# A change to a kernel

A Trainium2 kernel in raw Bass. Each change is traced through the code before it is run; then its result is given, and at the end why.

## The inputs

From the reference program:

~~~python
D_MODEL = 1024
BATCH = 1
SEQ = 256
DEPTH = 1
DEC_BATCH = 1
DEC_SEQ = 1024
PAST_LEN = 512
GRID_W = 64
HEAD_DIM = 128
N_HEADS = D_MODEL // HEAD_DIM
N_KV_HEADS = N_HEADS // 4
Q_BLOCK = 128
ROPE_THETA = 10000.0
ATTN_W = N_HEADS * HEAD_DIM
KV_W = N_KV_HEADS * HEAD_DIM
POOL_WINDOWS = (2, 4, 8, 16)
POOL_GROUPS = len(POOL_WINDOWS)
POOL_W = D_MODEL // 2
POOL_GC = POOL_W // POOL_GROUPS
IN_W = ATTN_W + 2 * KV_W + POOL_W + 2 * D_MODEL
N_EXP_GROUPS = 4
EXP_PER_GROUP = 4
N_EXPERTS = N_EXP_GROUPS * EXP_PER_GROUP
TOP_K = 2
D_EXPERT = 256
EPS = 1e-6
kernel_name = "hybrid_diffusion_prefix_gqa_pool_hiermoe_step"
_drawn_inputs = setup_inputs
def setup_inputs(seed: int = 0) -> dict:
    key = jax.random.key(seed)
    ks = jax.random.split(key, 26)
    f32 = jnp.float32
    nrm = lambda k, shape, s: jax.random.normal(k, shape, f32) * s
    return {
        'x_prompt': nrm(ks[0], (BATCH, SEQ, D_MODEL), 1.0),
        'x_sample': nrm(ks[1], (DEC_BATCH, DEC_SEQ, D_MODEL), 1.0),
        'cache_k': nrm(ks[2], (DEC_BATCH, DEPTH, PAST_LEN, N_KV_HEADS, HEAD_DIM), 1.0),
        'cache_v': nrm(ks[3], (DEC_BATCH, DEPTH, PAST_LEN, N_KV_HEADS, HEAD_DIM), 1.0),
        'c': nrm(ks[4], (DEC_BATCH, D_MODEL), 1.0),
        'c_ctx': nrm(ks[5], (D_MODEL,), 1.0),
        'norm1_g': 1.0 + nrm(ks[6], (DEPTH, D_MODEL), 0.02),
        'norm2_g': 1.0 + nrm(ks[7], (DEPTH, D_MODEL), 0.02),
        'w_ada': nrm(ks[8], (DEPTH, D_MODEL, 6 * D_MODEL), 0.5 * D_MODEL ** -0.5),
        'b_ada': nrm(ks[9], (DEPTH, 6 * D_MODEL), 0.02),
        'w_in': nrm(ks[10], (DEPTH, D_MODEL, IN_W), D_MODEL ** -0.5),
        'q_norm_g': 1.0 + nrm(ks[11], (DEPTH, HEAD_DIM), 0.02),
        'k_norm_g': 1.0 + nrm(ks[12], (DEPTH, HEAD_DIM), 0.02),
        'w_pool': nrm(ks[13], (DEPTH, POOL_GROUPS, POOL_GC, POOL_GC), POOL_GC ** -0.5),
        'pool_scale': 1.0 + nrm(ks[14], (DEPTH, POOL_W), 0.02),
        'w_branch_a': nrm(ks[15], (DEPTH, ATTN_W, D_MODEL), ATTN_W ** -0.5),
        'w_branch_b': nrm(ks[16], (DEPTH, POOL_W, D_MODEL), POOL_W ** -0.5),
        'w_out': nrm(ks[17], (DEPTH, D_MODEL, D_MODEL), D_MODEL ** -0.5),
        'w_router_group': nrm(ks[18], (DEPTH, D_MODEL, N_EXP_GROUPS), D_MODEL ** -0.5),
        'w_router_expert': nrm(ks[19], (DEPTH, D_MODEL, N_EXPERTS), D_MODEL ** -0.5),
        'w_exp_gate': nrm(ks[20], (DEPTH, N_EXPERTS, D_MODEL, D_EXPERT), D_MODEL ** -0.5),
        'w_exp_up': nrm(ks[21], (DEPTH, N_EXPERTS, D_MODEL, D_EXPERT), D_MODEL ** -0.5),
        'w_exp_down': nrm(ks[22], (DEPTH, N_EXPERTS, D_EXPERT, D_MODEL), D_EXPERT ** -0.5),
        'final_norm_g': 1.0 + nrm(ks[23], (D_MODEL,), 0.02),
    }
def setup_inputs(seed=0):
    import zlib
    import numpy as np
    out = dict(_drawn_inputs(seed))
    spreads = {}
    factors = {'cache_k': 8.0,
     'cache_v': 8.0,
     'norm1_g': 2.887,
     'norm2_g': 5.567,
     'q_norm_g': 8.0,
     'k_norm_g': 3.092,
     'pool_scale': 8.0,
     'final_norm_g': 2.902}
    for name, (base, spread) in spreads.items():
        noise = np.random.default_rng([zlib.crc32(name.encode()), seed]).standard_normal(out[name].shape)
        drawn = base * np.exp(spread * noise) if base else spread * noise
        out[name] = __import__('jax').numpy.asarray(drawn.astype(out[name].dtype))
    for name, factor in factors.items():
        out[name] = (out[name] * factor).astype(out[name].dtype)
    return out
~~~

## The kernel

This version passes the check below. Parts that the changes do not touch are left out, as marked.

~~~python
from collections import namedtuple
from contextlib import ExitStack
import numpy as np
import concourse.bass as bass
from concourse import mybir
ALU = mybir.AluOpType
ACT = mybir.ActivationFunctionType
AX = mybir.AxisListType
F32 = mybir.dt.float32
F32R = mybir.dt.float32r
I32 = mybir.dt.int32
P = 128
# ... lines 13 to 19 left out
GRP = HEADS // KV
# ... lines 21 to 42 left out
Unit = namedtuple("Unit", "u kv tok par keys key0")
# ... lines 44 to 46 left out
    def step(self, ins):
        ins.then_inc(self.sem, 1)
        self.n += 1
        self.eng.wait_ge(self.sem, self.extra + self.n)
# ... lines 51 to 55 left out
def build(nc, io, last_block=99):
    with ExitStack() as ctx:
# ... lines 58 to 67 left out
        psum = ctx.enter_context(nc.psum_tensor("psum", [P, 4096], F32))
# ... lines 69 to 84 left out
        q_row = [small(f"q_row{j}", [P, 2, GRP]) for j in range(2)]
# ... lines 86 to 90 left out
        rmax = small("rmax", [P, 4])
        nmax = small("nmax", [P, 2, GRP])
# ... lines 93 to 172 left out
        with nc.Block() as block:
# ... lines 174 to 258 left out
            def _(pe):
# ... lines 260 to 417 left out
                def both(*fs):
                    return lambda: [f(a) for f, a in fs]
                project(V0, 1)
                project(L0, 0, hooks={1: both((turn_v, 0), (turn_v, 1)), 2: both((short_score, 0), (turn_v, 2)), 3: both((turn_v, 3), (turn_v, 4)),
                                      4: both((turn_v, 5)), 5: both((short_score, 1), (short_turn, 0))})
                pe.wait_ge(s["s_out_a"], 1)
                pe.wait_ge(s["s_out_d"], 1)
                project(L0, 1, hooks={1: both((short_score, 2), (short_turn, 1)), 2: both((short_value, 0)), 3: both((short_value, 1)),
                                      4: both((short_score, 3), (short_turn, 2)), 6: both((short_value, 2)), 7: both((short_turn, 3), (short_value, 3))})
# ... lines 427 to 623 left out
            def _(dve):
# ... lines 625 to 640 left out
                own.step(nc.vector.reduce_sum(sel[:], ident[:].rearrange("p (j r) -> p r j", r=QUAD), AX.X))
# ... lines 642 to 797 left out
                def short_low(z):
                    dve.wait_ge(s["s_scored"], z + 1)
                    dve.wait_ge(s["s_exped"], GRP * z)
                    own.step(nc.vector.reduce_max(short_max_[:], psum[:, AUX[0]:AUX[0] + GRP * CTX].rearrange("p (g k) -> p g k", k=CTX), AX.X))
# ... lines 802 to 845 left out
        merged = at("merged", [P, KC, TOK], F32, RA)
        wo_hi = [at(f"wo_hi{k}", [P, D], F32R, RKV + 4 * k * KB) for k in range(KC)]
        WO_AT = [RKV + (32 + 4 * k) * KB for k in range(6)] + [RW, RW + 4 * KB]
        wo_raw = [at(f"wo_raw{k}", [P, D], F32, WO_AT[k]) for k in range(KC)]
        wo_lo = [at(f"wo_lo{k}", [P, D], F32R, WO_AT[k]) for k in range(KC)]
        mh = [at(f"mh{j}", [P, KC, P], F32R, A_AT[j]) for j in range(2)]
        ml = [at(f"ml{j}", [P, KC, P], F32R, A_AT[j] + 4 * KB) for j in range(2)]
        x1 = at("x1", [P, TILES, D], F32, RHL)
        gt1_row, m2_row, sh2_row = ([at(f"{n}{q}", [P, KC, P], F32, RHL + (o + 4 * q) * KB) for q in range(2)]
                                    for n, o in (("gt1_row", 40), ("m2_row", 48), ("sh2_row", 56)))
        h2 = [at(f"h2_{j}", [P, D], F32, RHL + (64 + 4 * j) * KB) for j in range(2)]
        gt2_row = [at(f"gt2_row{q}", [P, KC, P], F32, RA + (16 + 4 * q) * KB) for q in range(2)]
        x1T = at("x1T", [P, KC, P], F32, RHL + 72 * KB)
        route = at("route", [P, ROUTE_W], F32, RHL + 76 * KB)
        w_route = at("w_route", [P, KC, NR], F32, RHL + 79 * KB + 256)
        w_scaled = at("w_scaled", [P, 2, KC, NR], F32, RS)
        before_r = at("before_r", [P, P], F32R, RS + 1280)
        ones_r = at("ones_r", [P, P], F32R, RS + 1792)
        shift_logit = at("shift_logit", [P, 2, NR], F32, RS + 2304)
        logits = at("logits", [P, TILES, NR], F32, RS + 2560)
        for n in ("b_hi b_lo a_hi a_lo wo_hi wo_lo at_hi at_lo pl_hi pl_lo rows_ps rows_r rows_st mmB mmA b_out a_out a_in0 a_in1 ga_in merged last "
                  "mh ml mmO o_gated o_x1 sq rt turned x1T logit cst_ps consts wr w_scaled casts h2 h2_st0 h2_st1").split():
            s["m_" + n] = sem("b3_" + n)
        b_in = [sem(f"b3_b_in{q}") for q in range(4)]
        landed = [sem(f"b3_landed{t}") for t in range(TILES)]
        GB_IN, WO_IN = 16, 32
        X_IN = [48] * KC + [16] * (TILES - KC)
        Y_IN = [n + 16 for n in X_IN]
        loaded = [sem(f"b3_loaded{k}") for k in range(6)]
        row_in = {(n, q): loaded[2 * i + q] for i, n in enumerate(("m2", "sh2", "gt1")) for q in range(2)}
        POOL_IN = 16
        ROW_IN = {"m2": 32, "sh2": 32, "gt1": 16}
        ROW_AT = {"gt1": 2 * KC, "sh2": 3 * KC, "gt2": 5 * KC, "m2": 6 * KC}
        def row_of(name, q):
            a = 2 * ROW_AT[name]
            return io["rows"][a:a + 2 * KC, :].rearrange("(c q) n -> q c n", q=2)[q:q + 1].broadcast_to([P, KC, P])
        prob = [at(f"prob{j}", [P, GRP, LAT_KEYS], F32, RHL + 24 * j * KB) for j in range(2)]
        pT_hi = [[at(f"pT_hi{b}_{j}", [P, GRP * P], F32R, RHL + (48 + 8 * b + 4 * j) * KB) for j in range(2)] for b in range(3)]
        pT_lo = [[at(f"pT_lo{b}_{j}", [P, GRP * P], F32R, RHL + (50 + 8 * b + 4 * j) * KB) for j in range(2)] for b in range(3)]
        q_hi = [at(f"q_hi{j}", [P, GRP, P], F32R, RHL + (72 + 4 * j) * KB) for j in range(2)]
        q_lo = [at(f"q_lo{j}", [P, GRP, P], F32R, RHL + (74 + 4 * j) * KB) for j in range(2)]
        v_hi = at("v_hi", [P, KEY_TILES, KV * HD], F32R, RKV + 42 * KB)
        v_lo = at("v_lo", [P, KEY_TILES, KV * HD], F32R, RKV + 28 * KB)
        inv_row = at("inv_row", [P, GRP, P], F32, RW + 21 * KB)
        TP, PV, SPREAD = 2048, 3584, 1536
        for n in ("q_hi_r q_lo_r q_row scored neg_max exped turned0 turned1 turned2 t_hi0 t_hi1 t_hi2 t_lo0 t_lo1 t_lo2 "
                  "pv_unit pv_out dve_c fill zero v_hi v_lo inv spread row").split():
            s["a_" + n] = sem("b2_" + n)
        for n in "gate0 gate1 st".split():
            s["c_" + n] = sem("b2_late_" + n)
        def latent(u, kv):
            qt = u - 8 * kv
            return Unit(u, kv, (qt + CTX_TILES) * P, None, LAT_KEYS, CTX)
        def rows_of_q(x):
            return q_tab[:, bass.ds(x.u - 8 * x.kv + CTX_TILES, 1), x.kv, :, :].rearrange("p t c g -> p (t c) g")
        units = [latent(u, u // 8)._replace(par=u % 2) for u in range(16)]
        def uses(x, g):
            return 4 * x.u + g
        def banks_scored(x, g):
            return 12 * x.u + 3 * g
        def chunks(x, g):
            return range(3 * g, 3 * g + 3)
        def over_units(eng, prologue, step, epilogue, own=None, per=0, merge_weights=lambda: None):
            prologue()
            for kv in range(KV):
                with eng.Fori(0, 3) as i:
                    if own:
                        own.enter(i, per)
                    for r in (1, 2):
                        w, x, n = (latent(2 * i + 8 * kv + r + d, kv)._replace(par=(r + d) % 2) for d in (-1, 0, 1))
                        step(w, x, n)
                    if own:
                        own.leave(3)
                for u in ((7, 8) if kv == 0 else (15,)):
                    step(units[u - 1], units[u], units[u + 1] if u < 15 else None, second=(u == 7))
                if kv == 0:
                    merge_weights()
            epilogue(units[15])
        def first_unit(x):
            return isinstance(x.u, int) and x.u == 0
# ... lines 926 to 932 stand in the diff
        def routed(name, shape, dt=F32):
            r_at[0] += (4 * int(np.prod(shape[1:])) + 31) // 32 * 32
            return at(name, shape, dt, r_at[0] - (4 * int(np.prod(shape[1:])) + 31) // 32 * 32)
        gmax, psel, v1, v2, wexp = (routed(n, [P, TILES]) for n in ("gmax", "psel", "v1", "v2", "wexp"))
        rsub, geq, gsel = (routed(n, [P, TILES, EG]) for n in ("rsub", "geq", "gsel"))
        e_in, eeq, rest = (routed(n, [P, TILES, EPG]) for n in ("e_in", "eeq", "rest"))
        pick = [routed(f"pick{c}", [P, TILES, EPG]) for c in range(2)]
        by_expert = routed("by_expert", [P, TILES, EG, EPG])
        chosen = [routed(f"chosen{c}", [P, TILES, EPG, EG]) for c in range(2)]
        either = routed("either", [P, TILES, NE], F32R)
        place = routed("place", [P, TILES, NE])
        rsum = routed("rsum", [P, TILES])
        count = routed("count", [P, NE])
        fills = routed("fills", [P, NE, FILLS])
        n_tiles, ends, starts = (routed(n, [P, NE]) for n in ("n_tiles", "ends", "starts"))
        sums = routed("sums", [P, NE, NE])
        past = routed("past", [P, SPARE, NE])
        owner = routed("owner", [P, SPARE])
        beyond = routed("beyond", [P, TILES, NE])
        pos = routed("pos", [P, 2, TILES])
        posA, posB = (routed(n, [P, 2 * TILES]) for n in ("posA", "posB"))
        above = routed("above", [P, 2 * TILES, SLOTS])
        hotB = routed("hotB", [P, 2 * TILES, T], F32R)
        hotT = at("hotT", [P, 2 * TILES, SLOTS], F32R, RHL + 40 * KB)
        hotW = at("hotW", [P, 2 * TILES, 2, SLOTS], F32R, RHL + 45 * KB)
        w_hi_top = routed("w_hi_top", [P, 2 * TILES], F32R)
        w_lo_top = routed("w_lo_top", [P, 2 * TILES])
        id_sum = routed("id_sum", [P, SLOTS])
        trash = routed("trash", [P, SLOTS])
        assert r_at[0] <= RC
        k_at = [RHL + 57 * KB]
        def kept(name, shape, dt):
            k_at[0] += (4 * int(np.prod(shape[1:])) + 31) // 32 * 32
            return at(name, shape, dt, k_at[0] - (4 * int(np.prod(shape[1:])) + 31) // 32 * 32)
        ids = kept("ids", [P, SLOTS], I32)
        wrow = kept("wrow", [P, SPARE], I32)
        n_spare = kept("n_spare", [P, 1], I32)
        out_ids = kept("out_ids", [P, SLOTS], I32)
        w_slot = kept("w_slot", [P, SLOTS], F32)
        w_top = kept("w_top", [P, 2, TILES], F32)
        assert k_at[0] <= RHL + 60 * KB
        o = 0
        tabs = {}
        for n, w in ROUTE_TABLES:
            tabs[n] = route[:, o:o + w]
            o += w
        for n in "g_max e_sum e_dif e_w mask ranks onehot ids_ps weights_ps x_row dve_c".split():
            s["r_" + n] = sem("b4_" + n)
        gu_raw = [at(f"gu_raw{q}", [P, 2, KC, 2 * P], F32, RA + 16 * q * KB) for q in range(2)]
        gu_lo = [at(f"gu_lo{q}", [P, 2, KC, 2 * P], F32R, RA + 16 * q * KB) for q in range(2)]
        gu_hi = [at(f"gu_hi{q}", [P, 2, KC, 2 * P], F32R, RKV + 16 * q * KB) for q in range(2)]
        dn_hi = [at(f"dn_hi{q}", [P, 2, D], F32R, RKV + (32 + 8 * q) * KB) for q in range(2)]
        dn_raw = [at(f"dn_raw{q}", [P, 2, D], F32, RKV + (48 + 8 * q) * KB) for q in range(2)]
        dn_lo = [at(f"dn_lo{q}", [P, 2, D], F32R, RKV + (48 + 8 * q) * KB) for q in range(2)]
        xg = [at(f"xg{j}", [P, D], F32, RA + (32 + 4 * j) * KB) for j in range(2)]
        xT = [at(f"xT{q}", [P, KC, 4 * T], F32R, (RW + 8 * KB, RHL + 60 * KB)[q]) for q in range(2)]
        yst = [at(f"yst{j}", [P, D], F32, RHL + (40 + 4 * j) * KB) for j in range(2)]
        gu_x, gu_s = ([at(f"{n}{c}", [P, 2, 2 * T], F32, RHL + o * KB + 1728 * c) for c in range(2)] for n, o in (("gu_x", 74), ("gu_s", 48)))
        sig, hid = ([at(f"{n}{c}", [P, 2 * T], F32, RHL + o * KB + 896 * c) for c in range(2)] for n, o in (("sig", 52), ("hid", 54)))
        hid_hi = [at(f"hid_hi{q}", [P, 2, 2 * T], F32R, (RS + 2 * KB, RHL + 78 * KB)[q]) for q in range(2)]
        hid_lo = [at(f"hid_lo{q}", [P, 2, 2 * T], F32R, (RW + 22 * KB, RS)[q]) for q in range(2)]
        x_s = at("x_s", [P, KC, T], F32, RW + 8 * KB)
        sig_s, hid_s = (at(n, [P, 2, P], F32, RHL + o * KB) for n, o in (("sig_s", 48), ("hid_s", 49)))
        hidT_s = at("hidT_s", [P, 2, T], F32, RHL + 50 * KB)
        x_row = [kept(f"x_row{j}", [P, 1], I32) for j in range(2)]
        y_row = [kept(f"y_row{j}", [P, 1], I32) for j in range(2)]
        w_gu = io["w_gu"].rearrange("(e p) (c k n) -> e p c k n", p=P, k=KC, n=2 * P)
        w_dn = io["w_dn"].rearrange("(e p) (k n) -> e p k n", p=P, n=D)
        XT_PS, GU_PS, HT_PS, Y_PS = 2048, ((0, 512), (1024, 1536)), 1024, 3072
        def at_start(e, r):
            return isinstance(e, int) and e < 2 and r
        def turned_at(o):
            return psum[:, o:o + 1024].rearrange("p (b n) -> p b n", n=512)[:, :, 0:4 * T].rearrange("p b (k t) -> p b k t", t=T)
        x_turned = turned_at(XT_PS)
        for n in ("pool_c xg0 xg1 turned x_hi x_lo gu_in00 gu_in01 gu_in10 gu_in11 dn_in0 dn_in1 gu_hi gu_lo dn_hi dn_lo "
                  "gu gu_x gu_s prod sig hid hid_hi hid_lo down y y_st0 y_st1").split():
            s["e_" + n] = sem("b5_" + n)
        for n in "rows final all".split():
            s["f_" + n] = sem("b6_" + n)
        for n in "pool_c in turned xT gu sig hid_s hid hid_turned hidT down y y_st".split():
# ... lines 1013 to 1015 left out
        def over_experts(eng, step, own=None, per=0):
# ... lines 1017 to 1046 left out
        with nc.Block() as block:
# ... lines 1048 to 1154 left out
                def step(e, q):
                    if more(e, 2):
                        load_gu(e + 2, q, 0)
                        load_gu(e + 2, q, 1)
                    if later(e, 1) and more(e, 1):
                        load_dn(e + 1, 1 - q)
# ... lines 1161 to 1176 left out
            def _(pool):
                def split(x, w=None):
                    if not isinstance(x.u, int) or x.u > 1:
                        pool.wait_ge(s["a_scored"], 12 * x.u - 12)
# ... lines 1181 to 1184 left out
                    nc.gpsimd.tensor_copy(q_hi[x.par][:], q).then_inc(s["a_q_hi_r"], 1)
# ... lines 1186 to 1189 left out
                    nc.gpsimd.tensor_copy(q_row[x.par][:], rows_of_q(x)).then_inc(s["a_q_row"], 1)
                    pass_wait(pool)
                    nc.gpsimd.tensor_tensor(q_lo[x.par][:], q, q_hi[x.par][:], ALU.subtract).then_inc(s["a_q_lo_r"], 1)
                def step(w, x, n, second=False):
                    if n is not None:
                        split(n, w)
                def merge_weights():
# ... lines 1197 to 1199 left out
                over_units(pool, lambda: split(units[1]), step, lambda x: None, merge_weights=merge_weights)
# ... lines 1201 to 1220 left out
                def step(e, q):
                    if more(e, 2):
                        load_x(e + 2, 0)
                        load_x(e + 2, 1)
                    if later(e, 1):
                        add_y(e - 1, 0)
                        add_y(e - 1, 1)
# ... lines 1228 to 1257 left out
            def _(pe):
                def head(x, g):
# ... lines 1260 to 1271 left out
                    for b in range(3):
                        if b == 1 and not first_unit(x):
                            pe.wait_ge(s["a_exped"], 4 * x.u + g)
                        o = scores_at(x, g) + keys_at(g, b)
                        o = psum[:, o:o + 512]
                        k = slice(x.key0 + 512 * b, x.key0 + 512 * (b + 1))
                        pe.matmul(o, q_hi[x.par][:, g, :], kT_hi[:, x.kv, k], start=True, stop=False)
                        pe.matmul(o, q_hi[x.par][:, g, :], kT_lo[:, x.kv, k], start=False, stop=False)
                        pe.matmul(o, q_lo[x.par][:, g, :], kT_hi[:, x.kv, k], start=False, stop=True).then_inc(s["a_scored"], 1)
# ... lines 1281 to 1295 left out
                def block_(x, g):
                    if g == 0:
                        pe.wait_ge(s["a_exped"], 4 * x.u + 4)
                    for c in chunks(x, g):
                        b = c % 3
                        pe.wait_ge(s[f"a_t_lo{b}"], uses(x, g))
                        for h in range(GRP):
                            o = TP + 512 * b + h * P
                            k = keys_at(h, c // 4) + c % 4 * P
                            mm = pe.transpose(psum[:, o:o + P], prob[x.par][:, h, k:k + P], ident[:])
# ... lines 1306 to 1308 left out
                def tail(x):
# ... lines 1310 to 1314 left out
                    for h in range(GRP):
                        o = SPREAD + h * P
                        mm = pe.transpose(psum[:, o:o + P], einv[:, x.par, h:h + 1].broadcast_to([P, P]), ident[:])
# ... lines 1318 to 1320 left out
                def step(w, x, n, second=False):
                    for g in range(GRP):
                        block_(w, g)
                        if g < GRP - 1:
                            head(x, g + 1)
                    if n is not None:
                        head(n, 0)
                    tail(w)
                def prologue():
# ... lines 1330 to 1332 left out
                def epilogue(x):
# ... lines 1334 to 1336 left out
                over_units(pe, prologue, step, epilogue)
# ... lines 1338 to 1484 left out
                def step(e, q):
                    if later(e, 2) and more(e, 1):
                        turn(e + 1, 0)
                    gate_up(e, q, 0)
                    if not later(e, 2):
                        turn(e + 1, 0)
                    if later(e, 1):
                        down(e - 1, 1 - q, 0)
                    if more(e, 1):
                        turn(e + 1, 1)
                    gate_up(e, q, 1)
                    if later(e, 1):
                        down(e - 1, 1 - q, 1)
# ... lines 1498 to 1544 left out
            def _(act):
                def head(x, g):
# ... lines 1547 to 1551 left out
                    nc.scalar.activation(prob[x.par][:, g, 0:x.keys], psum[:, scores_at(x, g):scores_at(x, g) + x.keys], ACT.Exp, bias=nmax[:, x.par, g:g + 1],
                                         scale=q_row[x.par][:, 0, g:g + 1], accum_out=esum[:, x.par, g:g + 1]).then_inc(s["a_exped"], 1)
# ... lines 1554 to 1564 left out
                def step(w, x, n, second=False):
                    for g in range(GRP):
                        high(w, 3 * g + 1)
                        high(w, 3 * g + 2)
                        if g < GRP - 1:
                            high(w, 3 * g + 3)
                            head(x, g + 1)
                        if second:
                            v_high(1, g)
                    row(w)
                    if n is not None:
                        head(n, 0)
                    high(x, 0)
                def prologue():
# ... lines 1579 to 1584 left out
                def pool_high(k):
                    act.wait_ge(s["a_scored"], 12 * 16)
                    act.wait_ge(loaded[k], POOL_IN)
                    nc.scalar.copy(pool_hi[:, k, :], pool_raw[k][:]).then_inc(s["m_pl_hi"], 1)
                def epilogue(x):
# ... lines 1590 to 1596 left out
                def merge_weights():
# ... lines 1598 to 1604 left out
                over_units(act, prologue, step, epilogue, merge_weights=merge_weights)
# ... lines 1606 to 1667 left out
                def gu_high(e, q, c):
                    act.wait_ge(s[f"e_gu_in{q}{c}"], 8 * (e - q) + 16)
                    nc.scalar.copy(gu_hi[q][:, c], gu_raw[q][:, c]).then_inc(s["e_gu_hi"], 1)
                def dn_high(e, q):
                    act.wait_ge(s[f"e_dn_in{q}"], 8 * (e - q) + 16)
                    nc.scalar.copy(dn_hi[q][:], dn_raw[q][:]).then_inc(s["e_dn_hi"], 1)
                def from_low(e, c):
                    act.wait_ge(s["e_gu"], 2 * e + c + 1)
                    if later(e, 1):
                        act.wait_ge(s["e_gu_s"], 2 * e + c - 1)
                    nc.scalar.copy(gu_x[c][:], products(c)[:, :, 2 * T:4 * T]).then_inc(s["e_gu_x"], 1)
                def sigmoid(e, c):
                    act.wait_ge(s["e_gu_s"], 2 * e + c + 1)
                    if later(e, 1):
                        act.wait_ge(s["e_hid"], 2 * e + c - 1)
                    nc.scalar.activation(sig[c][:], gu_s[c][:, 0, :], ACT.Sigmoid).then_inc(s["e_sig"], 1)
                def hidden_high(e, q, c):
                    act.wait_ge(s["e_hid"], 2 * e + c + 1)
                    if later(e, 2):
                        act.wait_ge(s["e_down"], 2 * e - 2)
                    nc.scalar.copy(hid_hi[q][:, c, :], hid[c][:]).then_inc(s["e_hid_hi"], 1)
                def y_out(e, r):
                    act.wait_ge(s["e_down"], 2 * e + r + 1)
                    if later(e, 1):
                        act.wait_ge(s[f"e_y_st{r}"], 16 * e)
                    o = Y_PS if more(e, 1) else (Y_PS, 0)[r]
                    nc.scalar.mul(yst[r][0:T, :], psum[0:T, o:o + D], w_slot[0:T, bass.ds(2 * e + r, 1)]).then_inc(s["e_y"], 1)
                def step(e, q):
                    if later(e, 1) and more(e, 1):
                        x_high(e + 1, 1 - q, 0)
                    if more(e, 1):
                        gu_high(e + 1, 1 - q, 0)
                    from_low(e, 0)
                    if not later(e, 1):
                        x_high(1, 1, 0)
                        x_high(1, 1, 1)
                    sigmoid(e, 0)
                    hidden_high(e, q, 0)
                    if later(e, 1):
                        y_out(e - 1, 0)
                        if more(e, 1):
                            x_high(e + 1, 1 - q, 1)
                    if more(e, 1):
                        gu_high(e + 1, 1 - q, 1)
                    dn_high(e, q)
                    from_low(e, 1)
                    sigmoid(e, 1)
                    hidden_high(e, q, 1)
                    if later(e, 1):
                        y_out(e - 1, 1)
                x_high(0, 0, 0)
                x_high(0, 0, 1)
                over_experts(act, step)
                y_out(NE - 1, 0)
                y_out(NE - 1, 1)
                def body():
                    with act.Fori(0, SPARE) as i:
                        gate = psum[0:T, 0:2 * FE].rearrange("p (c h n) -> p c h n", c=2, h=2)[:, :, 0, :]
                        act.wait_ge(s["o_turned"], i + 1)
                        nc.scalar.copy(x_s[:].rearrange("p (b k) t -> p b k t", b=2), x_turned).then_inc(s["o_xT"], 1)
                        act.wait_ge(s["o_gu"], i + 1)
                        nc.scalar.activation(sig_s[0:T], gate, ACT.Sigmoid).then_inc(s["o_sig"], 1)
                        act.wait_ge(s["o_hid_turned"], i + 1)
                        nc.scalar.copy(hidT_s[:].rearrange("p c n -> p (c n)"), psum[:, HT_PS:HT_PS + 2 * T]).then_inc(s["o_hidT"], 1)
                        act.wait_ge(s["o_down"], i + 1)
                        nc.scalar.mul(yst[0][0:T, :], psum[0:T, Y_PS:Y_PS + D], w_slot[0:T, bass.ds(i + HOMES, 1)]).then_inc(s["o_y"], 1)
                    act.wait_ge(s["o_y"], SPARE)
                if_spare(act, body)
                act.sem_inc(s["f_clear"], 1)
                for t in range(TILES):
                    if t in BY_PE:
                        act.wait_ge(s["f_sum"], BY_PE.index(t) + 1)
                    else:
                        act.wait_ge(s["f_summed"], BY_DVE.index(t) + 1)
                    nc.scalar.activation(junk[t % 2][:], total(t), ACT.Square, accum_out=ssq[:, t:t + 1]).then_inc(s["f_sq"], 1)
                    act.wait_ge(s["f_sq"], t + 1)
                    if t % 2:
                        nc.scalar.activation(rstd[:, t - 1:t + 1], ssq[:, t - 1:t + 1], ACT.Sqrt, bias=eps[:], scale=1.0 / D).then_inc(s["f_rt"], 1)
            @block.vector
            def _(dve):
# ... lines 1748 to 1761 stand in the diff
                    dve.wait_ge(s[f"a_t_hi{b}"], uses(x, g) + 1)
                    nc.vector.tensor_tensor(pT_lo[b][g % 2][:], psum[:, TP + 512 * b:TP + 512 * b + 512], pT_hi[b][g % 2][:],
                                            ALU.subtract).then_inc(s[f"a_t_lo{b}"], 1)
                def inverse_sums(x):
                    if not first_unit(x):
                        dve.wait_ge(s["a_row"], x.u)
                    dve.wait_ge(s["a_exped"], 4 * x.u + GRP)
                    nc.vector.reciprocal(einv[:, x.par, :], esum[:, x.par, :]).then_inc(s["a_inv"], 1)
                def out(x):
                    dve.wait_ge(s["a_row"], x.u + 2)
                    dve.wait_ge(s["a_pv_unit"], x.u + 1)
                    nc.vector.tensor_tensor(qT[:, x.kv * GRP:(x.kv + 1) * GRP, bass.ds(x.tok, P)],
                                            psum[:, PV:PV + 512].rearrange("p (h n) -> p h n", n=P), inv_row[:], ALU.mult).then_inc(s["a_pv_out"], 1)
                def v_low(kv, g):
                    v = split_rows(kv, g)
                    dve.wait_ge(s["a_v_hi"], GRP * kv + g + 1)
                    nc.vector.tensor_tensor(v_lo[v], vals[v], v_hi[v], ALU.subtract).then_inc(s["a_v_lo"], 1)
                def step(w, x, n, second=False):
                    for g in range(GRP):
                        low(w, 3 * g + 1)
                        if g < GRP - 1:
                            head(x, g + 1)
                        elif n is not None:
                            head(n, 0)
                        low(w, 3 * g + 2)
                        if g < GRP - 1:
                            low(w, 3 * g + 3)
                        if second:
                            v_low(1, g)
                    inverse_sums(x)
                    out(w)
                    low(x, 0)
                def prologue():
                    head(units[0], 0)
                    for g in range(GRP):
                        if g < GRP - 1:
                            head(units[0], g + 1)
                        v_low(0, g)
                    inverse_sums(units[0])
                    head(units[1], 0)
                    low(units[0], 0)
                def pool_low(k):
                    dve.wait_ge(s["m_pl_hi"], k + 1)
                    nc.vector.tensor_tensor(pool_lo[:, k, :], pool_raw[k][:], pool_hi[:, k, :], ALU.subtract).then_inc(s["m_pl_lo"], 1)
                def epilogue(x):
                    for g in range(GRP):
                        low(x, 3 * g + 1)
                        low(x, 3 * g + 2)
                        if g < GRP - 1:
                            low(x, 3 * g + 3)
                    pool_low(0)
                    out(x)
                def merge_weights():
                    for q in range(2):
                        dve.wait_ge(s["m_b_hi"], q + 1)
                        nc.vector.tensor_tensor(wb_lo[q][:], wb_raw[q][:], wb_hi[q][:], ALU.subtract).then_inc(s["m_b_lo"], 1)
                dve.sem_inc(s["a_pv_out"], 1)
# ... lines 1819 to 1825 stand in the diff
                for k in range(1, 4):
                    pool_low(k)
                dve.wait_ge(s["m_pl_lo"], 4)
                def h_low(c):
                    dve.wait_ge(s["m_at_hi"], c + 1)
                    tt(h_lo[:, c, :], qT[:, c, :], h_hi[:, c, :], ALU.subtract).then_inc(s["m_at_lo"], 1)
                def b_low(n):
                    dve.wait_ge(s["m_b_hi"], n + 1)
                    tt(wb_lo[n % 4][:], wb_raw[n % 4][:], wb_hi[n % 4][:], ALU.subtract).then_inc(s["m_b_lo"], 1)
                def a_low(n):
                    dve.wait_ge(s["m_a_hi"], n + 1)
                    tt(wa_lo[n % 2][:], wa_raw[n % 2][:], wa_hi[n % 2][:], ALU.subtract).then_inc(s["m_a_lo"], 1)
                h_low(0)
                for c in range(KC):
                    if c + 1 < KC:
                        h_low(c + 1)
                    if c + 2 < KC:
                        b_low(c + 2)
                    if c == 5:
                        a_low(0)
                    dve.wait_ge(landed[c], GB_IN)
                    dve.wait_ge(s["m_mmB"], c + 1)
                    tt(merged[:, c, :], merged[:, c, :], psum[:, par_sets[c % 2]:par_sets[c % 2] + TOK], ALU.mult).then_inc(s["m_b_out"], 1)
                a_low(1)
                dve.wait_ge(s["m_b_out"], KC)
                def wo_low(k):
                    dve.wait_ge(s["m_wo_hi"], k + 1)
                    tt(wo_lo[k][:], wo_raw[k][:], wo_hi[k][:], ALU.subtract).then_inc(s["m_wo_lo"], 1)
                def gated(c, g, w):
                    v = stage[:, g:g + w]
                    own.step(tt(v, v, psum[:, par_sets[c % 2] + g:par_sets[c % 2] + g + w], ALU.mult))
                    return tt(merged[:, c, g:g + w], merged[:, c, g:g + w], v, ALU.add)
                for c in range(KC - 1):
                    wo_low(c)
                    if c:
                        a_low(c + 1)
                    dve.wait_ge(s["m_ga_in"], 16 * (c + 1))
                    dve.wait_ge(s["m_mmA"], c + 1)
                    own.step(tt(stage[:], stage[:], psum[:, par_sets[c % 2]:par_sets[c % 2] + TOK], ALU.mult))
                    dve.sem_inc(s["m_a_out"], 1)
                    tt(merged[:, c, :], merged[:, c, :], stage[:], ALU.add).then_inc(s["m_merged"], 1)
                wo_low(KC - 1)
                def low(t, n, ks=slice(0, KC)):
                    dve.wait_ge(s["m_mh"], n)
                    tt(ml[t % 2][:, ks, :], merged[:, ks, t * P:(t + 1) * P], mh[t % 2][:, ks, :], ALU.subtract).then_inc(s["m_ml"], 1)
                low(0, 1, slice(0, KC - 1))
                dve.wait_ge(s["m_ga_in"], 16 * KC)
                dve.wait_ge(s["m_mmA"], KC)
                for g, w in GROUPS:
                    gated(KC - 1, g, w).then_inc(s["m_last"], 1)
                low(0, 2, slice(KC - 1, KC))
                low(1, 3)
                dve.wait_ge(s["m_wr"], 16)
                for q in range(2):
                    tt(w_scaled[:, q, :, :], w_route[:], m2[:, :, q:q + 1].broadcast_to([P, KC, NR]), ALU.mult).then_inc(s["m_w_scaled"], 1)
                rows = "p k n -> p (k n)"
                def add_out(t):
                    q, o = int(t >= CTX_TILES), 1024 * (t % 2)
                    dve.wait_ge(s["m_mmO"], t + 1)
                    dve.wait_ge(row_in["gt1", q], ROW_IN["gt1"])
                    if t >= 2:
                        dve.wait_ge(s[f"m_h2_st{t % 2}"], 16 * (t // 2))
                    own.step(tt(h2[t % 2][:], psum[:, o:o + D], gt1_row[q][:].rearrange(rows), ALU.mult))
                    dve.sem_inc(s["m_o_gated"], 1)
                    dve.wait_ge(landed[t], X_IN[t])
                    tt(x1[:, t, :], x1[:, t, :], h2[t % 2][:], ALU.add).then_inc(s["m_o_x1"], 1)
                def inverse_root(t):
                    r, a, b = rstd[:, t:t + 1], nsq[:, t:t + 1], ntmp[:, t:t + 1]
                    dve.wait_ge(s["m_rt"], t + 1)
                    own.step(ts(a, ssq[:, t:t + 1], 1.0 / D, EPS, ALU.mult, ALU.add))
                    own.step(nc.vector.reciprocal(r, r))
                    own.step(tt(b, r, r, ALU.mult))
                    own.step(tt(b, b, a, ALU.mult))
                    own.step(ts(b, b, -0.5, 1.5, ALU.mult, ALU.add))
                    own.step(tt(r, r, b, ALU.mult))
                def modulate(t):
                    q = int(t >= CTX_TILES)
                    dve.wait_ge(row_in["m2", q], ROW_IN["m2"])
                    dve.wait_ge(row_in["sh2", q], ROW_IN["sh2"])
                    own.step(nc.vector.scalar_tensor_tensor(h2[t % 2][:], x1[:, t, :], rstd[:, t:t + 1], m2_row[q][:].rearrange(rows), ALU.mult, ALU.mult))
# ... lines 1906 to 1922 left out
                def first_max(hot, eq, x, top):
                    own.step(nc.vector.reduce_max(top, x, AX.X))
                    own.step(tt(eq[:], x, top.unsqueeze(2).broadcast_to(g4), ALU.is_equal))
                    own.step(tt(eq[:], eq[:], desc, ALU.mult))
                    own.step(nc.vector.reduce_max(rsum[:], eq[:], AX.X))
# ... lines 1928 to 1935 left out
                own.step(nc.vector.reduce_sum(e_in[:], by_expert[:].rearrange("p t g e -> p t e g"), AX.X))
# ... lines 1937 to 1949 left out
                own.step(nc.vector.reduce_sum(psel[:], rsub[:], AX.X))
# ... lines 1951 to 1960 left out
                own.step(nc.vector.reduce_sum(count[:], psum[:, COUNTS:COUNTS + TILES * NE].rearrange("p (t e) -> p e t", e=NE), AX.X))
                own.step(tt(fills[:], count[:].unsqueeze(2).broadcast_to([P, NE, FILLS]),
                            tabs["tile0"].unsqueeze(1).broadcast_to([P, NE, FILLS]), ALU.is_gt))
                own.step(nc.vector.reduce_sum(n_tiles[:], fills[:], AX.X))
                own.step(tt(sums[:], tabs["upto"].rearrange("p (e f) -> p e f", f=NE), n_tiles[:].unsqueeze(1).broadcast_to([P, NE, NE]), ALU.mult))
                own.step(nc.vector.reduce_sum(ends[:], sums[:], AX.X))
# ... lines 1967 to 1975 left out
                for c in range(2):
                    x = by_expert[:].rearrange("p t g e -> p t (g e)")
                    own.step(tt(x, place[:], chosen[c][:].rearrange("p t e g -> p t (e g)"), ALU.mult))
                    own.step(nc.vector.reduce_sum(pos[:, c, :], x, AX.X))
# ... lines 1980 to 1999 left out
                own.step(nc.vector.reduce_sum(owner[:], past[:], AX.X))
# ... lines 2001 to 2036 left out
                def step(e, q):
                    if later(e, 1) and more(e, 1):
                        x_low(e + 1, 1 - q, 0)
                    if more(e, 1):
                        gu_low(e + 1, 1 - q, 0)
                    if not later(e, 1):
                        x_low(1, 1, 0)
                        x_low(1, 1, 1)
                    hidden(e, 0)
                    hidden_low(e, q, 0)
                    if later(e, 1) and more(e, 1):
                        x_low(e + 1, 1 - q, 1)
                    if more(e, 1):
                        gu_low(e + 1, 1 - q, 1)
                    else:
                        dn_low(e, q)
                    hidden(e, 1)
                    hidden_low(e, q, 1)
                    if more(e, 1):
                        dn_low(e, q)
# ... lines 2057 to 2179 left out
~~~

## The check

Each version is built for the chip and then run in the instruction-level simulator with its race detector on. The run must end, and the outputs must be finite and agree with the reference within bounds. A version can fail by a data race, a semaphore race, a deadlock, NaN or inf, wrong values, a read of memory that it has not written, or a refusal by the build. The simulator fills memory that was never written with NaN and refuses most reads of bytes that still belong to an earlier tile. The race detector takes semaphore waits and drains, with what follows from them, as order. Queue order serves between TensorE's matmuls and transposes, except in the row-tile case below; on another engine it does not order a compute instruction's write after an earlier compute instruction's read, whatever the distance. It also counts as data races, when nothing orders them, two engines on one PSUM bank and 32-partition quadrant, reads included; two matmuls from different row tiles of one tiling mode into one bank and quadrant; and two Pool instructions in which different Q7 cores both read or both write the same 16 partitions, the cores being counted from each operand's start partition. A wait on an engine's compute instruction covers its earlier compute instructions. Most reads of SBUF or PSUM bytes last written under another tensor's name are refused, padding included.

## Change 1, to the kernel above

~~~diff
--- before.py
+++ after.py
@@ -926,7 +926,7 @@
         def scores_at(x, g):
             return g % 2 * (2048 if first_unit(x) else 512)
         def keys_at(g, b):
-            return 512 * ((b + 2) % 3 if g % 2 else b)
+            return 512 * (2 - b if g % 2 else b)
         def split_rows(kv, g):
             return slice(None), slice(CTX_TILES + 3 * g, CTX_TILES + 3 * g + 3), slice(kv * HD, (kv + 1) * HD)
         r_at = [RKV + 32 * KB]
@@ -1748,14 +1748,13 @@
                 own = Tally(dve, s["a_dve_c"])
                 def head(x, g):
                     at_ = lambda b: psum[:, scores_at(x, g) + keys_at(g, b):scores_at(x, g) + keys_at(g, b) + 512]
-                    dve.wait_ge(s["a_scored"], banks_scored(x, g) + 1)
-                    nc.vector.reduce_max(rmax[:, 0:1], at_(0), AX.X)
+                    o = scores_at(x, g) + 512 * (g % 2)
+                    both = psum[:, o:o + 1024]
                     dve.wait_ge(s["a_scored"], banks_scored(x, g) + 2)
-                    own.step(nc.vector.reduce_max(rmax[:, 1:2], at_(1), AX.X))
-                    own.step(nc.vector.tensor_tensor(rmax[:, 3:4], rmax[:, 0:1], rmax[:, 1:2], ALU.max))
+                    own.step(nc.vector.reduce_max(rmax[:, 2 * (g % 2) + 1:2 * (g % 2) + 2], both, AX.X))
                     dve.wait_ge(s["a_scored"], banks_scored(x, g) + 3)
-                    own.step(nc.vector.reduce_max(rmax[:, 2:3], at_(2), AX.X))
-                    nc.vector.scalar_tensor_tensor(nmax[:, x.par, g:g + 1], rmax[:, 2:3], rmax[:, 3:4], q_row[x.par][:, 1, g:g + 1],
+                    own.step(nc.vector.reduce_max(rmax[:, 2 * (g % 2):2 * (g % 2) + 1], at_(2), AX.X))
+                    nc.vector.scalar_tensor_tensor(nmax[:, x.par, g:g + 1], rmax[:, 2 * (g % 2):2 * (g % 2) + 1], rmax[:, 2 * (g % 2) + 1:2 * (g % 2) + 2], q_row[x.par][:, 1, g:g + 1],
                                                    ALU.max, ALU.mult).then_inc(s["a_neg_max"], 1)
                 def low(x, c):
                     b, g = c % 3, c // 3
@@ -1819,7 +1818,7 @@
                 dve.wait_ge(s["a_q_hi_r"], 1)
                 nc.vector.tensor_tensor(q_lo[0][:], qT[:, 0:GRP, CTX:CTX + P], q_hi[0][:], ALU.subtract).then_inc(s["a_q_lo_r"], 1)
                 own.step(nc.vector.tensor_copy(q_row[0][:], q_tab[:, CTX_TILES, 0, :, :]))
-                over_units(dve, prologue, step, epilogue, own, 24, merge_weights=merge_weights)
+                over_units(dve, prologue, step, epilogue, own, 16, merge_weights=merge_weights)
                 own = Tally(dve, s["r_dve_c"])
                 tt, ts = nc.vector.tensor_tensor, nc.vector.tensor_scalar
                 dve.wait_ge(s["a_pv_out"], 17)
~~~

### Trace

1. Hunks in diff order.
 - `keys_at`: the offset for odd g changes from `512 * ((b + 2) % 3)` to `512 * (2 - b)`. It touches score banks in PSUM and key positions in `prob`.
 - Vector `head`: two single-bank maxima and a combining max become one 1024-wide maximum. The +1 wait goes. `rmax` columns now depend on g%2.
 - `over_units(dve, ..., own, 24` becomes 16, which touches the tally on `a_dve_c`.

2. `keys_at`, by hand. Even g gives 0, 512, 1024 for b=0,1,2, as before. Odd g gave 1024, 0, 512 and now gives 1024, 512, 0. With `scores_at` of 512 for odd g, b=0,1,2 land at columns 1536, 1024, 512, which are banks 3, 2, 1 (formerly 3, 1, 2). In the first unit odd g has base 2048, so the banks are 6, 5, 4 (formerly 6, 4, 5). The map is one-to-one and the three banks are the same set. The bank of b=0 is unchanged.

3. Does every reader follow the new key order? PE writes `o = scores_at(x, g) + keys_at(g, b)` from keys `x.key0 + 512 * b`. The exponential copies the contiguous range `scores_at(x, g):scores_at(x, g) + x.keys` into `prob[x.par][:, g, ...]`, so key block b of head g sits at `keys_at(g, b)`. The transpose reads `k = keys_at(h, c // 4) + c % 4 * P` in head h. For h=1, c=5 this is 512+128 = 640, which is where b=1, second chunk, now lies. For h=3, c=11 it is 0+384. For h=0, c=0 it is 0. Writer and reader use one function, and row sums do not depend on order.

4. Does PE overwrite a bank still being read? Steady units: head g=1 writes bank 3 at b=0 while head 0 owns banks 0, 1, 2. At b=1, `pe.wait_ge(s["a_exped"], 4 * x.u + g)` requires the previous head's exponential, and only then are banks 2 and 1 written. Head g=2 writes bank 0 at b=0 while head 1 owns 1, 2, 3. Bank 0's last exponential was head 0, already awaited at b=1 of head 1. Its b=1 and b=2 follow the wait for head 1. Head g=3 writes bank 3 first; head 1's exponential was awaited at b=1 of head 2. The exponential takes its bias from `nmax`, so the Vector maxima of that head precede it. Swapping banks 1 and 2 happens wholly after the wait.

5. First unit: b=1 has no such wait in the printed lines, and lines 1260-1271 are left out. Even heads stay on banks 0 to 2 and odd heads on 4 to 6. For head 3, bank 6 still comes first, and bank 6 already had to wait for head 1's exponential, which reads all three banks at once. Swapping the later two banks asks for nothing beyond that. Transposes of unit 0 into `TP` banks 4 to 6 come after `a_exped` reaches 4 at g==0.

6. Does the wide maximum cover the right banks? `o = scores_at(x, g) + 512 * (g % 2)`. Even: columns 0 to 1023, banks 0 and 1, which are b=0 and b=1. Odd steady: 512+512 = 1024 to 2047, banks 2 and 3, which are b=1 and b=0. Odd in unit 0: 2560 to 3583, banks 5 and 6, again b=1 and b=0. The wait is `banks_scored(x, g) + 2`; for unit 0 head 1 that is 5, meaning both blocks are complete, since matmuls complete in program order. Dropping the wait for +1 loses nothing, because +2 includes it.

7. PSUM collision during that read? After +2, PE may be writing b=2: bank 2 for even g, bank 1 for odd, bank 4 for odd in unit 0. None lies inside the wide read. PE's next head at b=0 goes to bank 3 (after even) or bank 0 (after odd), also outside both Vector reads. Its b=1 waits for the exponential in steady units. The last read, `at_(2)`, waits for +3 and uses the changed `keys_at`, hence bank 1 for odd g, the one just written.

8. Is a two-bank Vector read legal? The Trainium skill's advanced-details page states that one instruction may read several PSUM banks on trn2, and there is a single tensor input. The operand is fp32, [P, 1024], starting on a bank boundary.

9. `rmax` columns: even g uses 1 then 0, odd g uses 3 then 2, all inside `[P, 4]`. Both maxima go through `own.step`, which waits for the increment, so the `scalar_tensor_tensor` reads completed values. Its operands are the new max, the wide max and `q_row[...][:, 1, g:g+1]`, with op0 max and op1 mult. This gives max of all 1536 scores times the row factor, as before.

10. Write after read on `rmax`: the final op of head g has no own wait; could a later head overwrite columns it reads? Order of heads in the prologue: unit 0 heads 0, 1, 2, 3, then unit 1 head 0. In `step`: heads 1, 2, 3, then the next unit's head 0. Parity alternates everywhere, across loop edges and through unit 15. Head g+1 writes the other pair and its step wait comes after the final op of head g on the Vector queue, which covers that op. Head g+2 may then rewrite the pair. The question closes on the alternating columns.

11. `nmax` reuse: the slot of unit u head g was read by the exponential of unit u-2. The a_scored +3 wait follows PE's wait for much later exponentials, so this still holds.

12. Tally: one loop trip runs `step` twice, each with heads 1, 2, 3 and the next head 0, so 8 heads. Formerly 3 counted steps each gave 24; now 2 each give 16, matching the new argument. The old first maximum was uncounted, which fits 24. The loop contains no other `own.step`: `low`, `out`, `inverse_sums`, `v_low` increment other semaphores. Lines 51-55 with `enter` and `leave` are left out, but they take the per-trip count from this argument, and the constants agree. The next tally is on `r_dve_c`.

13. Weighing: no fault was found. The riskiest new access is the 1024-wide read beside PE's third bank; it is closed by `2 - b`, which places b=2 outside the pair, together with the +2 wait. The next riskiest is `rmax` reuse, closed by the parity columns and the following head's step wait. The version is expected to pass.

Verdict before the run: it passes the check (chance of passing: 91 in 100).

### Result

The version passed the check. It also gave the right result on a Trainium2 chip.

## Why change 1 passed

A near version failed with a data race:

~~~text
RaceCondition: Single-core race (core 0)
WRITE(rmax_66) without proper synchronization with prior op READ(rmax_66) which is DVE instruction #327, but this WRITE is only synchronized with DVE instructions through #326.
Prior Instruction I-9164 : DVE TensorScalarPtr wait:S[b2_dve_c]>=3 out=[dt.float32@nmax_67_set:[[8, 128], [1, 1]]] in=[dt.float32@rmax_66_set+2:[[4, 128], [1, 1]], dt.float32@rmax_66_set+3:[[4, 128], [1, 1]], dt.float32@q_row0_59_set+4:[[8, 128], [1, 1]]] op0=AluOpType.max reverse0=False op1=AluOpType.mult reverse1=False apply_transpose=False is_tensor_scalar_addr=False is_scalar_tensor_tensor=True is_tensor_tensor_scan=False negate_second_output=False  update:S[b2_neg_max]++1
[cut]
~~~

From that version to this one:

~~~diff
--- before.py
+++ after.py
@@ -1752,8 +1752,8 @@
                     both = psum[:, o:o + 1024]
                     dve.wait_ge(s["a_scored"], banks_scored(x, g) + 2)
-                    own.step(nc.vector.reduce_max(rmax[:, 3:4], both, AX.X))
+                    own.step(nc.vector.reduce_max(rmax[:, 2 * (g % 2) + 1:2 * (g % 2) + 2], both, AX.X))
                     dve.wait_ge(s["a_scored"], banks_scored(x, g) + 3)
-                    own.step(nc.vector.reduce_max(rmax[:, 2:3], at_(2), AX.X))
-                    nc.vector.scalar_tensor_tensor(nmax[:, x.par, g:g + 1], rmax[:, 2:3], rmax[:, 3:4], q_row[x.par][:, 1, g:g + 1],
+                    own.step(nc.vector.reduce_max(rmax[:, 2 * (g % 2):2 * (g % 2) + 1], at_(2), AX.X))
+                    nc.vector.scalar_tensor_tensor(nmax[:, x.par, g:g + 1], rmax[:, 2 * (g % 2):2 * (g % 2) + 1], rmax[:, 2 * (g % 2) + 1:2 * (g % 2) + 2], q_row[x.par][:, 1, g:g + 1],
                                                    ALU.max, ALU.mult).then_inc(s["a_neg_max"], 1)
                 def low(x, c):
~~~

The place most likely to break is the scratch tile `rmax`. In `head`, the closing `scalar_tensor_tensor` reads two columns of `rmax` and increments only `a_neg_max`; in the first unit nothing in `head` waits on it before the next head's first maximum. The near version wrote the wide maximum to `rmax[:, 3:4]` in every head. Its message names exactly that pair: the prior read is a `TensorScalarPtr` taking `rmax_66_set+2` and `rmax_66_set+3`, DVE instruction #327, while the new write is "only synchronized with DVE instructions through #326". The write is likely the next head's wide maximum. By the checker's stated rule, Vector queue order does not order a write after an earlier read.

Here the columns are `2 * (g % 2) + 1` and `2 * (g % 2)`, so the next head writes the other pair. Heads run 0, 1, 2, 3, 0, ..., so parity always alternates. The next head's `own.step` waits on Vector increments issued after the earlier read, and a wait on an engine's compute instruction covers its earlier compute instructions. When the pair returns two heads later, the read is ordered.

The bank order `512 * (2 - b if g % 2 else b)` makes the first two score blocks adjacent and leaves the third outside the wide read, while the count 16 matches 8 heads of two steps.

The trace in hindsight. The forecast was right. Step 10 decided it: it asked whether the unwaited `scalar_tensor_tensor` could still be reading when `rmax` is rewritten, and closed this on alternating columns plus the following head's step wait, which is the difference from the near version.

Step 11 is loose: "PE's wait for much later exponentials". For unit u, head g, b=1, PE waits for `a_exped` at 4u+g; the exponential of unit u-2, head g, is number 4u-8+g+1, seven counts earlier, so the conclusion holds. Step 7 is inexact for the first unit: after an even head, the next head's b=0 goes to bank 6 there, not bank 3, which is also outside the Vector reads.

Steps 5 and 12 rested partly on left-out lines: the first unit's waits in PE's `head`, and the bodies of `enter` and `leave`. The pass settles both for the checker; the chip run gave right values.

To carry over. When a change cuts steps from a repeated Vector sequence that reuses scratch columns, check that each rewrite follows a wait covering the last read of those columns, and recount the per-trip tally.
